# A change to a kernel

A Trainium2 kernel in raw Bass. Each change is traced through the code before it is run; then its result is given, and at the end why.

## The inputs

From the reference program:

~~~python
D_MODEL = 2048
BATCH = 1
SEQ = 256
DEPTH = 1
DEC_BATCH = 8
DEC_SEQ = 16
PAST_LEN = 128
CHUNK = 64
Q_BLOCK = 128
SPARSE_Q_BLOCK = CHUNK
MLA_HEADS = D_MODEL // 256
MLA_NOPE = 128
MLA_ROPE = 64
MLA_V = 128
KV_LORA = 512
DSA_HEADS = D_MODEL // 256
DSA_HEAD_DIM = 128
IDX_HEADS = 16
IDX_DIM = 64
TOPK_MAX = 256
N_BUCKETS = 32
MAX_DISTANCE = 128
ROPE_THETA = 10000.0
EPS = 1e-6
WIDTH_A = MLA_HEADS * MLA_V
WIDTH_B = DSA_HEADS * DSA_HEAD_DIM
MIX_WIDTH = WIDTH_A + WIDTH_B
IN_SPLITS = (MLA_HEADS * (MLA_NOPE + MLA_ROPE), KV_LORA, MLA_ROPE, WIDTH_A,
             WIDTH_B, WIDTH_B, WIDTH_B, IDX_HEADS * IDX_DIM, IDX_DIM, IDX_HEADS, WIDTH_B)
IN_WIDTH = sum(IN_SPLITS)
kernel_name = "hybrid_mla_dsa_streaming_step"
_drawn_inputs = setup_inputs
def setup_inputs(seed: int = 0) -> dict:
    key = jax.random.key(seed)
    ks = jax.random.split(key, 24)
    nrm = lambda k, shape, s=1.0: jax.random.normal(k, shape, jnp.float32) * s
    return {
        "x_prompt": nrm(ks[0], (BATCH, SEQ, D_MODEL)),
        "x_sample": nrm(ks[1], (DEC_BATCH, DEC_SEQ, D_MODEL)),
        "cache_mla_ckv": nrm(ks[2], (DEPTH, DEC_BATCH, PAST_LEN, KV_LORA)),
        "cache_mla_krope": nrm(ks[3], (DEPTH, DEC_BATCH, PAST_LEN, MLA_ROPE)),
        "cache_dsa_k": nrm(ks[4], (DEPTH, DEC_BATCH, PAST_LEN, DSA_HEADS, DSA_HEAD_DIM)),
        "cache_dsa_v": nrm(ks[5], (DEPTH, DEC_BATCH, PAST_LEN, DSA_HEADS, DSA_HEAD_DIM)),
        "cache_idx_k": nrm(ks[6], (DEPTH, DEC_BATCH, PAST_LEN, IDX_DIM)),
        "c_prompt": nrm(ks[7], (BATCH, D_MODEL)),
        "c_sample": nrm(ks[8], (DEC_BATCH, D_MODEL)),
        "w_ada": nrm(ks[9], (DEPTH, D_MODEL, 3 * D_MODEL), 0.5 * D_MODEL ** -0.5),
        "b_ada": nrm(ks[10], (DEPTH, 3 * D_MODEL), 0.02),
        "ln_gain": 1.0 + nrm(ks[11], (DEPTH, D_MODEL), 0.02),
        "w_in": nrm(ks[12], (DEPTH, D_MODEL, IN_WIDTH), D_MODEL ** -0.5),
        "mla_kv_gain": 1.0 + nrm(ks[13], (DEPTH, KV_LORA), 0.02),
        "w_uk": nrm(ks[14], (DEPTH, MLA_HEADS, MLA_NOPE, KV_LORA), KV_LORA ** -0.5),
        "w_uv": nrm(ks[15], (DEPTH, MLA_HEADS, MLA_V, KV_LORA), KV_LORA ** -0.5),
        "rel_bias": nrm(ks[16], (N_BUCKETS, DSA_HEADS), 0.5),
        "out_gain_a": 1.0 + nrm(ks[17], (DEPTH, WIDTH_A), 0.02),
        "out_gain_b": 1.0 + nrm(ks[18], (DEPTH, WIDTH_B), 0.02),
        "w_out": nrm(ks[19], (DEPTH, MIX_WIDTH, D_MODEL), MIX_WIDTH ** -0.5),
        "final_gain": 1.0 + nrm(ks[20], (D_MODEL,), 0.02),
    }
def setup_inputs(seed=0):
    import zlib
    import numpy as np
    out = dict(_drawn_inputs(seed))
    spreads = {}
    factors = {'mla_kv_gain': 7.98,
     'out_gain_a': 156.158,
     'out_gain_b': 162.162,
     'final_gain': 23.331,
     'cache_mla_ckv': 8.0,
     'cache_mla_krope': 8.0}
    for name, (base, spread) in spreads.items():
        noise = np.random.default_rng([zlib.crc32(name.encode()), seed]).standard_normal(out[name].shape)
        drawn = base * np.exp(spread * noise) if base else spread * noise
        out[name] = __import__('jax').numpy.asarray(drawn.astype(out[name].dtype))
    for name, factor in factors.items():
        out[name] = (out[name] * factor).astype(out[name].dtype)
    return out
~~~

## The kernel

This version passes the check below. Parts that the changes do not touch are left out, as marked.

~~~python
from contextlib import ExitStack
import numpy as np
import concourse.bass as bass
from concourse import mybir
F32 = mybir.dt.float32
F32R = mybir.dt.float32r
ALU = mybir.AluOpType
ACT = mybir.ActivationFunctionType
AX = mybir.AxisListType
P = 128
D = 2048
KT = D // P
NT = 3
TOK = NT * P
SEQ, DB, DS, PAST = 256, 8, 16, 128
HEADS, HD, ROPE, LORA = 8, 128, 64, 512
CB = LORA // P
IH, IE = 16, 64
NKEY = PAST + DS
# ... lines 20 to 29 left out
NDELTA = 2 * SEQ
# ... lines 31 to 35 left out
NPB = 5
GL = 4
MQ = 4
def chunks():
# ... lines 40 to 44 left out
    for kind in ("qi", "qb", "gb"):
        out += [(kind, j, 4, 2) for j in range(4)]
    out += [("gate", r, 1, 1) for r in range(2)]
    out += [("wo", c, 2, NT) for c in range(4)]
    return out
CHUNKS = chunks()
CHUNK_OF = {ch[:2]: c for c, ch in enumerate(CHUNKS)}
def units():
# ... lines 53 to 62 left out
    ga2, gate0 = CHUNK_OF["ga", 2], CHUNK_OF["gate", 0]
# ... lines 64 to 66 left out
    gate = of("gate", 0) + of("gate", 1)
    for n, u in enumerate(dense):
        out.append(u)
        if CHUNKS[u[0]][0] in ("qi", "qb") and u[1] % 2:
            out += [gate.pop(0), gate.pop(0)]
# ... lines 72 to 74 left out
UNITS = units()
FIRST_UNIT = {ch[:2]: UNITS.index((c, 0)) for c, ch in enumerate(CHUNKS)}
def rings():
    slots, before, counts, last = [], [], [0, 0], {}
    for u, (c, _) in enumerate(UNITS):
# ... lines 80 to 83 left out
        before.append(last.get(slot))
        last[slot] = u
    return slots, before
# ... lines 87 to 92 left out
        at = order.index(u)
# ... lines 94 to 97 left out
WHOLE = ("ada", "gate")
SPLIT_UNITS = [u for u, (c, _) in enumerate(UNITS) if CHUNKS[c][0] not in WHOLE]
SPLIT_OF = {u: n for n, u in enumerate(SPLIT_UNITS)}
W3_UNITS = [UNITS.index((CHUNK_OF["wo", 3], k)) for k in range(KT // 2)]
GB3_UNITS = [UNITS.index((CHUNK_OF["gb", 3], k)) for k in range(KT // 4)]
LAST_UNIT = {ch[:2]: UNITS.index((c, KT // ch[2] - 1)) for c, ch in enumerate(CHUNKS)}
# ... lines 104 to 107 left out
def banks():
    out, before, ring = [], [], 0
    for kind, j, _, nb in CHUNKS:
        if kind == "ada":
            mine = [NPB]
        elif kind == "gate":
            mine = [4]
        elif (kind, j) == ("ga", 0):
            mine = [3, 4]
# ... lines 117 to 125 stand in the diff
                ring += nb
        before.append([sum(x.count(b) for x in out) for b in mine])
        out.append(mine)
    return out, before
BANKS, BEFORE = banks()
STEP_BANKS = {
    "gains": "S", "bias": "O", "xT": "T", "xS": "S", "rb": "S", "modT": "O", "ckT": "T", "kiT": "S", "qrT": "T", "qrsT": "TO",
    "kn": "O", "vm": "O", "mp": "S", "mt": "T", "mv": "O", "ql": "O", "ss": "S", "sp": "S", "so": "O", "oa": "O", "ysq": "O",
    "ip": "ST", "is": "ST", "iacc": "O", "kl": "TO", "dp": "S", "dt": "T", "dv": "O",
    "ds": "S", "dsp": "S", "dso": "O", "dsoT": "T", "dsn": "O",
}
ROUNDS = [(2, 0, 3), (2, 3, 2)] + [(1, 3 * n, 3) for n in range(2)] + [(1, 6, 2)]
ROUNDS += [(0, 3 * n, 3) for n in range(2)] + [(0, 6, 2)]
def plan():
    rows = [[] for _ in UNITS]
    def put(u, *steps):
        rows[u] += steps
    def run(u, kind, n, stride=1):
        for i in range(n):
            rows[u + stride * i].append((kind, i))
# ... lines 146 to 148 left out
    run(1, "xT", 6, 2)
    run(2, "xS", 6, 2)
    put(13, ("gains", 0))
    for q in range(4):
        u = LAST_UNIT["ada", q]
        put(u, ("modT", q))
        for kind in ("h", "hl"):
            put(u, (kind, 2 * q), (kind, 2 * q + 1))
    u = LAST_UNIT["ada", 3]
    put(u + 4, ("ld_const", 0))
    put(u + 4, ("bias", 0))
    put(u + 8, ("bias_rd", 0))
    put(u + 5, ("ld_kvg", 0))
    for n in range(CB):
# ... lines 163 to 169 stand in the diff
    run(u + 1, "rq", NT)
    run(u + 2, "qrT", 2)
    put(u + 4, ("qrsT", 0))
    u += 5
    for h in range(HEADS + 1):
        if h < HEADS:
            put(max(u + h - 4, LAST_UNIT["m1", 0] + 5), ("ld_ukT", h))
        if h:
            put(u + h, ("kn", h - 1))
    run(u + HEADS + 1, "vm", 4)
    u = max(u + HEADS + 5, LAST_UNIT["qn", 3] + 1)
    for h in range(HEADS + 2):
        for kind, lag in (("mp", 0), ("mt", 1), ("mv", 2)):
            if 0 <= h - lag < HEADS:
                put(u + h, (kind, h - lag))
    put(u, ("ld_krc", 0))
    for n in range(HEADS):
        put(u + HEADS + n // 2, ("ld_uk", n))
    u += HEADS + 2
    run(u, "ql", HEADS)
    put(u, ("krc", 0))
    u += HEADS
# ... lines 192 to 210 stand in the diff
    put(u + 8, ("ysq", 0))
    put(u + 6, ("kic", 0))
    u = max(u + 9, LAST_UNIT["ga", 3] + 2)
    for i in range(8):
# ... lines 215 to 221 stand in the diff
    for i in range(9):
        if i:
            put(u + i, ("iacc", i - 1))
        if i < 8:
            put(u + i, ("is", i))
    u += 8
    run(u, "tk", len(ROUNDS), 2)
# ... lines 229 to 238 stand in the diff
    for n in range(DB + 3):
        for kind, lag in (("dsoT", 3), ("dsp", 1), ("dso", 2), ("ds", 0), ("ks", -1)):
            if 0 <= n - lag < DB and (kind, n - lag) != ("ks", 0):
# ... lines 242 to 255 stand in the diff
                put(u + h, (kind, h - lag))
    u += HEADS + 2
    put(u + 1, ("ld_res", 0))
    for i in range(8):
        put(max(u - 7 + i, u - 5), ("osq", 8 + i))
    put(u + 1, ("ysq", 1))
    for i in range(8):
        v = max(u + 2 + i // 2, LAST_UNIT["gb", i // 2] + (6 if i >= 6 else 2))
# ... lines 264 to 270 stand in the diff
        put(max(w0 + 1, v - 2 + (i >= 6)) + i // 2, ("yh", 8 + i))
    put(max(w0, u + 1), ("ld_gate", 0), ("ld_fgain", 0))
    return rows
PLAN = plan()
def uses():
    count, table = {"S": 0, "T": 0, "O": 0}, {}
    for row in PLAN:
        for kind, i in row:
            for bank in STEP_BANKS.get(kind, ""):
                if kind == "iacc" and i:
# ... lines 281 to 286 left out
INDEX_PARTS = [(1, 0, 2, 0), (1, 4, 2, 1), (0, 0, 4, 1), (1, 8, 2, 2), (1, 12, 2, 3), (0, 8, 4, 3)]
def unit_cols(kind):
    return {"m0": 320, "m1": 336, "ada": 1024, "gate": 1024}.get(kind, 512 if kind in ("ckv", "kb", "vb", "wo") else 256)
def packed_units(w_ada, w_in, w_out):
    w_ada, w_in, w_out = (w.reshape(KT, P, -1).transpose(1, 0, 2) for w in (w_ada, w_in, w_out))
    col0 = {"ckv": CKV0, "kb": KB0, "vb": VB0, "ga": GA0, "qi": QI0, "gb": GB0, "qb": QB0}
    out = np.zeros((len(UNITS), P, UCOL), np.float32)
    for u, (c, k) in enumerate(UNITS):
        kind, j, per, _ = CHUNKS[c]
        n = unit_cols(kind)
        ks = slice(per * k, per * (k + 1))
        dst = out[u, :, 0:per * n].reshape(P, per, n)
        if kind == "ada":
            for a in range(2):
                dst[:, :, 512 * a:512 * (a + 1)] = w_ada[:, ks, a * D + 512 * j:a * D + 512 * (j + 1)]
        elif kind == "gate":
            dst[:] = w_ada[:, ks, 2 * D + 1024 * j:2 * D + 1024 * (j + 1)]
        elif kind == "wo":
            dst[:] = w_out[:, ks, 512 * j:512 * (j + 1)]
        elif kind in ("m0", "m1"):
            for h in range(4):
                c0 = QA0 + 192 * (h + 4 * (kind == "m1")) + P
                dst[:, :, ROPE * h:ROPE * (h + 1)] = w_in[:, ks, c0:c0 + ROPE]
            c0 = KR0 if kind == "m0" else KI0
            dst[:, :, 256:n] = w_in[:, ks, c0:c0 + n - 256]
        elif kind == "qn":
            for h in range(2):
                c0 = QA0 + 192 * (2 * j + h)
                dst[:, :, P * h:P * (h + 1)] = w_in[:, ks, c0:c0 + P]
        else:
            dst[:] = w_in[:, ks, col0[kind] + n * j:col0[kind] + n * (j + 1)]
# ... lines 318 to 324 left out
def constants():
# ... lines 326 to 335 left out
    onehot = np.zeros((32, NDELTA), np.float32)
    delta = np.arange(NDELTA) - (SEQ - 1)
    onehot[rel_bucket(np.minimum(delta, SEQ - 1)), np.arange(NDELTA)] = 1
# ... lines 339 to 343 left out
def program(nc, i, o, ctx):
# ... lines 345 to 360 left out
    comb = fixed("comb", [P, DB, NKEY])
# ... lines 362 to 374 left out
    def at(name, kib, shape, dt=F32):
        off = u0 + int(kib * 1024)
        assert off + 4 * int(np.prod(shape[1:])) <= 229344, name
# ... lines 378 to 387 left out
    onehot = at("onehot", 89, [P, NDELTA])
    biasv = at("biasv", 91, [P, NDELTA])
# ... lines 390 to 418 left out
    wsel = at("wsel", 0, [P, DB, 2, P])
# ... lines 420 to 441 left out
    hankel = at("hankel", 62, [P, HEADS, SEQ])
    corner = at("corner", 60.5, [P, 2, P])
    vp = at("vp", 28, [P, 2, HEADS * HD])
    o_bT = at("o_bT", 16, [P, HEADS, TOK])
    kcT = [at("kcT0", 28, [P, HEADS, NKEY]), at("kcT1", 61.5, [P, HEADS, NKEY])]
    vcs = [at("vc0", 42, [P, HEADS * HD]), at("vc1", 66, [P, HEADS * HD])]
    vs = at("vs", 12, [P, HEADS * HD])
    dsoS = at("dsoS", 94, [P, 2 * P])
    znew = at("znew", 33, [P, DB, P])
# ... lines 451 to 460 stand in the diff
    gtmp = at("gtmp", 52, [P, NT, 512])
    sqf = at("sqf", 62, [P, 512])
    w_hx = [at("w_hx0", 16, [P, UCOL], F32R)] + [at(f"w_hx{n}", 78 + 4 * n, [P, UCOL], F32R) for n in range(1, 4)]
    ps = [nc.alloc_psum_tensor(f"proj{n}", [P, 512], F32) for n in range(NPB)]
    bank = {n: nc.alloc_psum_tensor(f"bank{n}", [P, 512], F32) for n in "STO"}
    ps += [bank["O"], bank["S"], bank["T"]]
    bias_d = nc.dram_tensor("bias_scratch", [HEADS, NDELTA], F32).ap()
    skew_d = nc.dram_tensor("bias_rows_scratch", [HEADS, P, NDELTA], F32).ap()
# ... lines 469 to 473 left out
    def sem(name):
        if name not in sems:
            sems[name] = ctx.enter_context(nc.semaphore(name))
        return sems[name]
    raw_loaded = [sem(f"raw_loaded{n}") for n in range(RAW + ARAW)]
    hi_ready, lo_ready, unit_used = sem("hi_ready"), sem("lo_ready"), sem("unit_used")
    proj_free = [sem(f"proj_free{n}") for n in range(NPB + 3)]
# ... lines 481 to 492 left out
    landed = [16 * sum(SLOT[v] == SLOT[u] for v in range(u + 1)) for u in range(len(UNITS))]
# ... lines 494 to 507 left out
    def filled(eng, kind, n, b=None):
        b = b or STEP_BANKS[kind][-1]
        eng.wait_ge(full[b], USES[kind, n, b] + 1)
    def emptied(eng, kind, n, b=None):
        b = b or STEP_BANKS[kind][-1]
        eng.wait_ge(free[b], USES[kind, n, b] + 1)
    def moved(eng, kind, j):
        c = CHUNK_OF[kind, j]
        for b, before in zip(BANKS[c], BEFORE[c]):
            eng.wait_ge(proj_free[b], before + 1)
    staged = [ch[:2] for ch in CHUNKS if ch[0] in ("kb", "ga", "vb", "gb")]
    staged_count = {ch: 16 * sum(2 if x[0] in ("kb", "vb") else 1 for x in staged[:n + 1]) for n, ch in
# ... lines 520 to 525 left out
    def _(sp):
        sp.dma_start(c_rows[:, 0, :], i["c_sample"].rearrange("j (k p) -> (j k) p", p=P)).then_inc(sem("c_in"), 16)
        sp.dma_start(c_rows[0:KT, 1, :], i["c_prompt"].rearrange("j (k p) -> (j k) p", p=P)).then_inc(sem("c_in"), 16)
        sp.dma_start(eye[:], i["c_eye"]).then_inc(sem("eye_in"), 16)
        for t in range(NT):
            sp.dma_start(x_sb[:, t, :], x_rows[0][:, t] if t < 2 else x_rows[1]).then_inc(sem(f"x_in{t}"), 16)
        for u in LOADS:
            c, k = UNITS[u]
            kind, j, per, _ = CHUNKS[c]
            slot = SLOT[u]
            if SLOT_BEFORE[u] is not None:
                sp.wait_ge(unit_used, SLOT_BEFORE[u] + 1)
            w = per * unit_cols(kind)
            sp.dma_start(raw_of(u)[:, 0:w], i["units"][u, :, 0:w]).then_inc(raw_loaded[slot], 16)
        for t in range(NT):
            rows = out_rows["y"][0][:, t] if t < 2 else out_rows["y"][1]
            for name, cols in (("y_lo", slice(0, D // 2)), ("y_hi", slice(D // 2, D))):
                sp.wait_ge(sem(name), t + 1)
                sp.dma_start(rows[:, cols], res[:, t, cols]).then_inc(sem("y_out"), 16)
        sp.wait_ge(sem("y_out"), 16 * 2 * NT)
    @block.gpsimd
    def _(pool):
        pool.memset(ones[:], 1.0).then_inc(sem("ones_set"), 1)
        def load(dst, src, name):
            pool.dma_start(dst, src).then_inc(sem(name), 16)
        def ld_small(_):
# ... lines 552 to 557 left out
        def ld_const(_):
# ... lines 559 to 562 left out
            for g in range(4):
                load(modA[32 * g:32 * (g + 1), :, :],
                     bass.AP(i["b_ada"].tensor, 2 * D + 256 * g, [[0, 32], [1024, 2], [1, 256]]), "gate_b_in")
        def bias(_):
            emptied(pool, "bias", 0)
            load(bias_d, biasv[0:HEADS, :], "bias_out")
        def bias_rd(_):
            pool.wait_ge(sem("bias_out"), 16)
            load(skew_d, bass.AP(bias_d.tensor, 0, [[NDELTA, HEADS], [0, P], [1, NDELTA]]), "skew_out")
        def ld_skew(_):
            pool.wait_ge(sem("skew_out"), 16)
            for h in range(HEADS):
                load(hankel_s[DS * h:DS * (h + 1), :],
                     bass.AP(skew_d.tensor, h * P * NDELTA + P - 1, [[NDELTA - 1, DS], [1, NKEY]]), "hankel_s_in")
        def ld_mask(_):
# ... lines 578 to 580 left out
            for h in range(HEADS):
                load(comb[DS * h:DS * (h + 1), :, :],
                     bass.AP(nsel_d.tensor, 0, [[NKEY, DS], [DS * NKEY, DB], [1, NKEY]]), "comb_in")
        def ckn(_):
# ... lines 585 to 587 left out
        def rk(_):
# ... lines 589 to 595 left out
            for j in range(HEADS):
                load(wcol[DS * j:DS * (j + 1), :, :],
                     bass.AP(wi_d.tensor, 2 * j, [[IH, DS], [IH * DS, DB], [1, 2]]), "wcol_in")
        def ld_kvg(_):
            filled(pool, "xT", 5)
            filled(pool, "xS", 5)
            load(kvg[:], bass.AP(i["mla_kv_gain"].tensor, 0, [[0, P], [1, LORA]]), "kvg_in")
        def ld_uvT(q):
            pool.wait_ge(unit_used, LAST_UNIT["ada", 3] + 1)
# ... lines 605 to 615 left out
        def ld_krc(_):
            filled(pool, "mp", HEADS - 1)
            load(krcT[0:ROPE, :, 0:P], i["krope_t"], "krcT_in")
        def ld_ckT(b):
            if b == 0:
                filled(pool, "ql", HEADS - 1)
            if b >= 3:
                filled(pool, "ss", b - 3)
            load(ckvcT[:, b % 3, :, 0:P], i["ckv_t"][b], f"ckvcT_in{b % 3}")
        def ld_ck(b):
            if b == 0:
                pool.wait_ge(sem("ckv_out"), 32)
            if b >= 4:
                filled(pool, "so", b - 4)
            load(ckvc[:, b % 4, :], i["cache_mla_ckv"][0, b], f"ckvc_in{b % 4}")
        def ld_cn(b):
            if b == 0:
                pool.wait_ge(sem("cnew_zero"), 1)
            if b >= 2:
                filled(pool, "so", b - 2)
            load(cnew[0:DS, b % 2, :], o["ckv_s"][0, b], f"cnew_in{b % 2}")
        def ld_kic(_):
# ... lines 638 to 640 left out
            pool.memset(wsel[:], 0.0).then_inc(sem("wsel_zero"), 1)
        def ld_g(n):
# ... lines 643 to 649 left out
                filled(pool, "dt", HEADS - 1)
            stored(pool, "ga" if n < 8 else "gb", n // 2 % 4)
            load(gate_slot(n)[0], g_d[n], gate_slot(n)[1])
        def ld_k(t):
            if t == 0:
                pool.wait_ge(sem("y_done"), 8)
                stored(pool, "kb", 1)
# ... lines 657 to 666 stand in the diff
            filled(pool, "dsp", DB - 1)
            load(vp[:], out_rows["vb"][0], "vp_in")
        def ld_kc(b):
            if b == 0:
                filled(pool, "is", DB - 1)
                filled(pool, "kl", NT - 1)
            if b >= 2:
                filled(pool, "ds", b - 2)
            load(kcT[b % 2][:, :, 0:P], i["dsa_k_t"][b], f"kcT_in{b % 2}")
        def ld_vc(b):
            if b == 0:
                stored(pool, "vb", 1)
# ... lines 679 to 688 stand in the diff
            load(res[:, 0:2, :], x_rows[0], "res_in")
            load(res[:, 2, :], x_rows[1], "res_in")
        def yh(n):
            src = o_aT if n < 8 else o_bT
            pool.wait_ge(sem("hT_hi_ready"), KT + n + 1)
            nc.gpsimd.tensor_tensor(hT_lo[:, n, :], src[:, n % 8, :], hT_hi[:, n, :].bitcast(F32),
                                    ALU.subtract).then_inc(sem("hT_ready"), 1)
        def st_gate(j):
            moved(pool, "gate", j)
# ... lines 698 to 700 left out
        def ld_gate(_):
            filled(pool, "dv", HEADS - 1)
            filled(pool, "dsn", 1)
            pool.wait_ge(gate_out, 16 * 8)
            load(gateB[:, 0, :], bass.AP(gate_d.tensor, 0, [[0, P], [1, D]]), "gateB_in")
            for b in range(DB):
                load(gateB[DS * b:DS * (b + 1), 1, :], bass.AP(gate_d.tensor, D * (b + 1), [[0, DS], [1, D]]), "gateB_in")
        def ld_fgain(_):
            stored(pool, "gb", 3)
            filled(pool, "dv", HEADS - 1)
            load(fgain[:], bass.AP(i["final_gain"].tensor, 0, [[0, P], [1, D]]), "fgain_in")
        steps = {f.__name__: f for f in (ld_small, ld_const, ld_hankel, bias, bias_rd, ld_skew, ld_mask, ckn, rk, ld_kvg, ld_uvT,
                                         ld_ukT, ld_uk, ld_krc, ld_ckT, ld_ck, ld_cn,
                                         ld_kic, ld_g, ld_k, ld_v, ld_kc, ld_vc, yh, st_gate, ld_res, ld_gate, ld_fgain)}
        for u, (c, k) in enumerate(UNITS):
            kind, j = CHUNKS[c][:2]
            if last_unit(u) and (kind, j) in staged_count:
# ... lines 718 to 722 left out
                else:
                    n = 2 * j + (8 if kind == "gb" else 0)
# ... lines 725 to 729 left out
        stored(pool, "gb", 3)
# ... lines 731 to 734 left out
    def _(act):
        chain = sem("act_chain")
        links = [0]
        def link(ins):
            links[0] += 1
            ins.then_inc(chain, 1)
            act.wait_ge(chain, links[0])
        def copy(out, in_, scale=1.0, func=ACT.Copy, **kw):
            return nc.scalar.activation(out, in_, func, scale=scale, **kw)
        def split(u):
# ... lines 745 to 752 left out
            elif n >= SPLIT:
# ... lines 754 to 756 left out
        def evict(c, u):
            kind, j, per, nb = CHUNKS[c][:4]
            act.wait_ge(unit_used, u + 1)
            if kind == "qi" and j == 0:
# ... lines 761 to 767 left out
            for n, b in enumerate(BANKS[c]):
# ... lines 769 to 773 left out
                elif kind == "ckv":
                    ins = copy(ckvn[:, n, :], src[:])
                elif kind in ("m0", "m1"):
# ... lines 777 to 779 left out
                elif kind == "qn":
                    ins = copy(qnT[:, 2 * j + n, :], src[:, 0:TOK], scale=MLA_SCALE)
                elif kind == "qb":
                    ins = copy(q_bT[:, 2 * j + n, :], src[:, 0:TOK], scale=DSA_SCALE)
                elif kind == "qi":
                    copy(q_iT[:, 2 * j + n, :], src[:, 0:SEQ])
                    ins = copy(q_isT[:, :, 2 * j + n, :], src[:, SEQ:TOK].rearrange("p (b t) -> p b t", t=DS))
                else:
                    w = 512 if nb == NT else TOK
# ... lines 789 to 802 left out
        def xr(_):
            act.wait_ge(sem("xms"), 1)
            nc.scalar.activation(stat[:, 12:15], stat[:, 8:11], ACT.Sqrt).then_inc(sem("xrms"), 1)
        def h(m):
            pair = slice(2 * m, 2 * m + 2)
            act.wait_ge(sem("mod_ready"), m // 2 + 1)
            emptied(act, "xT", 5)
            emptied(act, "xS", 5)
# ... lines 811 to 813 left out
            link(ins)
            act.wait_ge(sem("h_ready"), m + 1)
            copy(hT_hi[:, pair, :], xsT[:, pair, :]).then_inc(sem("hT_hi_ready"), 2)
        def ckn(_):
# ... lines 818 to 825 left out
        def ckT(t):
            filled(act, "ckT", t, "T")
# ... lines 828 to 876 left out
        def ss(b):
            sample_exp("ss", b)
        def ds(b):
            act.wait_ge(sem("ds_max"), b + 1)
            expo(b % 2, [(0, NKEY, 0)]).then_inc(sem("ds_exp"), 1)
        def sp(b):
            filled(act, "sp", b, "S")
# ... lines 884 to 892 left out
        def dso(b):
            filled(act, "dso", b, "O")
            if b:
                filled(act, "dsoT", b - 1)
            copy(dsoS[:], bank["O"][:, 0:2 * P]).then_inc(free["O"], 1)
        def osq_(n):
            src = o_aT if n < 8 else o_bT
            if n == 0:
                emptied(act, "oa", 1)
            if n >= 8:
                emptied(act, "dv", n - 8)
            if n == 8:
                emptied(act, "dsn", 1)
                filled(act, "dso", DB - 1)
# ... lines 907 to 923 left out
        def ip(n):
            if n:
                act.wait_ge(sem("ip_sum"), n)
# ... lines 927 to 935 left out
        def kl(t):
            filled(act, "kl", t, "T")
            copy(kT[:, 0:4, P * t:P * (t + 1)],
                 bank["T"][:].rearrange("p (h s) -> p h s", s=P)).then_inc(free["T"], 1)
        steps = {"gains": gains, "bias": bias, "xsq": xsq, "xr": xr, "h": h, "ckn": ckn, "ckT": ckT,
                 "kiT": kiT_,
                 "qrT": qrT_, "qrsT": qrsT_, "vm": vm_, "mp": mp, "mt": mt, "ss": ss, "sp": sp,
                 "osq": osq_, "ysq": ysq, "y": y, "yh": yh, "ip": ip, "is": is_, "kl": kl, "dp": dp,
                 "dt": dt,
                 "ds": ds, "dsp": dsp, "dso": dso}
# ... lines 946 to 958 left out
        for u, (c, k) in enumerate(UNITS):
            for v in splits(u):
                split(v)
            if last_unit(u) and CHUNKS[c][0] not in ("wo", "gate"):
# ... lines 963 to 984 left out
    def _(dve):
        chain = sem("dve_chain")
        links = [0]
        def link(ins):
            links[0] += 1
            ins.then_inc(chain, 1)
            dve.wait_ge(chain, links[0])
        V = nc.vector
# ... lines 993 to 1002 left out
        def xsq(t):
            dve.wait_ge(sem(f"x_in{t}"), 16)
            half = x_sb[:, t, D // 2:D]
            link(V.tensor_tensor_reduce(sqx[:, 1, :], half, half, 1.0, 0.0, ALU.mult, ALU.add,
                                        stat[:, 2 * t + 1:2 * t + 2]))
        def xr(_):
            dve.wait_ge(sem("xsq"), NT)
            sums = stat[:, 0:6].rearrange("p (t g) -> p t g", g=2)
            link(V.tensor_reduce(stat[:, 8:11], sums, AX.X, ALU.add))
            V.tensor_scalar(stat[:, 8:11], stat[:, 8:11], 1.0 / D, EPS, ALU.mult, ALU.add).then_inc(sem("xms"), 1)
            dve.wait_ge(sem("xrms"), 1)
            link(V.reciprocal(stat[:, 12:15], stat[:, 12:15]))
# ... lines 1015 to 1020 left out
        def turned(kind, n, b, i):
            t, g = i % NT, i // NT
            emptied(dve, "rb", 0)
# ... lines 1024 to 1031 left out
        def modT_(n):
            filled(dve, "modT", n)
            part = modT[:, :, MQ * n:MQ * (n + 1), :]
            emptied(dve, "gains", 0)
# ... lines 1036 to 1040 left out
            emptied(dve, "modT", n)
# ... lines 1042 to 1044 left out
        def h(m):
            dve.wait_ge(sem("mod_ready"), m // 2 + 1)
            emptied(dve, "xT", 5)
            emptied(dve, "xS", 5)
            smp = xsT[:, 2 * m:2 * m + 2, SEQ:TOK].rearrange("p k (b t) -> p k b t", t=DS)
            for a, op in ((1, ALU.mult), (0, ALU.add)):
                cols = modT[:, a, 2 * m:2 * m + 2, 1:9].unsqueeze(3).broadcast_to([P, 2, DB, DS])
                ins = V.tensor_tensor(smp, smp, cols, op)
                if a:
                    link(ins)
# ... lines 1055 to 1060 left out
        def ckn(_):
# ... lines 1062 to 1064 left out
            link(V.reciprocal(stat[:, 24:27], stat[:, 24:27]))
# ... lines 1066 to 1069 left out
        def rotate(out, src, cos, sin, w):
# ... lines 1071 to 1079 left out
            link(V.tensor_tensor(t[3], src[..., 0:32], sin, ALU.mult))
            V.tensor_tensor(out[..., 0:32], t[0], t[1], ALU.subtract)
            return V.tensor_tensor(out[..., 32:64], t[2], t[3], ALU.add)
        def rk(_):
# ... lines 1084 to 1090 left out
            link(rotate(krd[:, :, 0, :], misc[:, :, 0:ROPE], cossin[:, 0], cossin[:, 1], NT * 32))
# ... lines 1092 to 1102 left out
        def prompt_max(kind, h_, mask, between=None):
# ... lines 1104 to 1114 left out
            dve.wait_ge(sem(kind + "_exp"), h_ + 1)
            link(V.reciprocal(stat[:, 44 + 2 * e:46 + 2 * e], stat[:, 36 + 2 * e:38 + 2 * e]))
            for p0, w, s0 in ((0, P, 0), (P, 2 * P, 1)):
                ins = V.tensor_scalar(probs[:, e, p0:p0 + w], probs[:, e, p0:p0 + w],
                                      stat[:, 44 + 2 * e + s0:45 + 2 * e + s0], None, ALU.mult)
            ins.then_inc(sem(kind + "_probs"), 1)
        def mp(h_):
# ... lines 1122 to 1133 stand in the diff
            dve.wait_ge(sem("comb_in"), 16 * HEADS)
            dve.wait_ge(sem("hankel_s_in"), 16 * HEADS)
            link(V.tensor_tensor(comb[:], comb[:], hankel_s[:].unsqueeze(1).broadcast_to([P, DB, NKEY]), ALU.add))
        def mv(h_):
            filled(dve, "mv", h_, "O")
            V.tensor_copy(o_aT[:, h_, 0:SEQ], bank["O"][:, 0:SEQ]).then_inc(free["O"], 1)
        def dv(h_):
# ... lines 1141 to 1146 left out
        def krc_(_):
# ... lines 1148 to 1151 left out
        def st(b):
            if b == 0:
                V.memset(cnew[:].rearrange("p e c -> p (e c)"), 0.0).then_inc(sem("cnew_zero"), 1)
            if b >= 3:
                filled(dve, "ss", b - 3)
            V.tensor_copy(ckvcT[:, b % 3, :, P:NKEY],
                          ckvT[:, :, SEQ + DS * b:SEQ + DS * (b + 1)]).then_inc(sem("st_new"), 1)
        def sample_max(kind, b):
            filled(dve, kind, b, "S")
            e = b % 2
            if kind == "ss":
                V.tensor_reduce(stat[:, 32 + 2 * e:33 + 2 * e], bank["S"][:, 0:NKEY], AX.X, ALU.max,
                                negate=True).then_inc(sem("ss_max"), 1)
                dve.wait_ge(free["S"], USES["ss", b, "S"] + 1)
            else:
                V.tensor_tensor_reduce(probs[:, e, 0:NKEY], bank["S"][:, 0:NKEY], comb[:, b, :], 1.0, -BIG, ALU.add,
                                       ALU.max, stat[:, 40 + 2 * e:41 + 2 * e]).then_inc(free["S"], 1)
                dve.wait_ge(free["S"], USES["ds", b, "S"] + 1)
# ... lines 1170 to 1172 left out
            link(V.reciprocal(stat[:, 44 + 2 * e:45 + 2 * e], stat[:, 36 + 2 * e:37 + 2 * e]))
            scale = stat[:, 44 + 2 * e:45 + 2 * e]
            if kind == "ss":
                V.tensor_scalar(probs[:, e, 0:NKEY], probs[:, e, 0:NKEY], scale, None,
                                ALU.mult).then_inc(sem("ss_probs"), 1)
            else:
                V.tensor_scalar(probs[:, e, 0:P], probs[:, e, 0:P], scale, None, ALU.mult)
                V.tensor_scalar(znew[:, b, DS * b:DS * (b + 1)], probs[:, e, P:NKEY], scale, None,
                                ALU.mult).then_inc(sem("ds_probs"), 1)
        def ss(b):
            sample_max("ss", b)
        def ds(b):
            sample_max("ds", b)
        def so(b):
            filled(dve, "so", b, "O")
# ... lines 1188 to 1198 left out
        def ysq(g):
            emptied(dve, "ysq", g)
            link(V.reciprocal(rstds[g][:], rstds[g][:]))
        def y(n):
            src = o_aT if n < 8 else o_bT
            blk = src[:, n % 8, :]
            link(V.scalar_tensor_tensor(out=blk, in0=blk, scalar=gcol[:, KT + n:KT + n + 1], in1=rstds[n // 8][:],
# ... lines 1206 to 1208 left out
        def wsel_(_):
            dve.wait_ge(sem("wsel_zero"), 1)
            dve.wait_ge(sem("wcol_in"), 16 * HEADS)
            for b in range(DB):
                for a in range(2):
                    ins = V.tensor_scalar(wsel[:, b, a, DS * b:DS * (b + 1)], diag[:], wcol[:, b, a:a + 1], None,
                                          ALU.mult)
            ins.then_inc(sem("wsel_ready"), 1)
        def kic_(_):
            V.tensor_copy(kicT[:, :, P:NKEY],
                          kiT[:, SEQ:TOK].rearrange("p (b t) -> p b t", t=DS)).then_inc(sem("kic_new"), 1)
        def ip(n):
            if n == 0:
                V.tensor_copy(idx[:, 0, 0:P], negmask[:, 0:P])
                link(V.tensor_copy(idx[:, 1, :], negmask[:, P:3 * P]))
            t, g0, per, _ = INDEX_PARTS[n]
            w = SEQ if t else P
            for a, b in enumerate("ST"):
                emptied(dve, "ip", n, b)
                for q in range(per):
# ... lines 1229 to 1232 left out
                    if a == 0 or q < per - 1:
                        link(ins)
            ins.then_inc(sem("ip_sum"), 1)
            dve.wait_ge(sem("ip_sum"), n + 1)
        def iacc(b):
            if b == DB - 1:
                filled(dve, "iacc", b, "O")
                link(V.memset(idx[:, 2, NKEY:NKEY + PAD_S], BIG))
                V.tensor_copy(idx[:, 2, 0:NKEY], bank["O"][:, 0:NKEY]).then_inc(free["O"], 1)
                emptied(dve, "iacc", b)
        def tk(n):
            t, r0, nr = ROUNDS[n]
            w = {0: P, 1: SEQ, 2: NKEY + PAD_S}[t]
            total = (TOPK_P if t < 2 else TOPK_S + PAD_S) // 8
            for r in range(r0, r0 + nr):
                src, dst = (idx, work) if r % 2 == 0 else (work, idx)
                link(V.max(mx8[:], src[:, t, 0:w]))
                link(V.match_replace(dst[:, t, 0:w], mx8[:], src[:, t, 0:w], TAKEN))
            if r0 + nr == total:
                V.tensor_scalar(nsel[:, t, 0:w], dst[:, t, 0:w], -2.0e38, NEG, ALU.is_ge,
                                ALU.mult).then_inc(sem("nsel_ready"), 1)
        def kl(t):
# ... lines 1255 to 1267 stand in the diff
                V.tensor_copy(qbd[:, b % 2, hh, DS * (hh % 2):DS * (hh % 2 + 1)],
                              q_bT[:, hh, SEQ + DS * b:SEQ + DS * (b + 1)])
            V.tensor_copy(kcT[b % 2][:, :, P:NKEY], kT[:, :, SEQ + DS * b:SEQ + DS * (b + 1)]).then_inc(sem("ks_new"), 1)
        def dsoT(b):
            filled(dve, "dsoT", b)
            dst = o_bT[:, :, SEQ + DS * b:SEQ + DS * (b + 1)].rearrange("p (g m) t -> p m g t", m=2)
            for m in range(2):
                own = bank["T"][:, P * m:P * (m + 1)].rearrange("p (g q) -> p g q", q=32)[:, :, DS * m:DS * (m + 1)]
                ins = V.tensor_copy(dst[:, m], own)
            ins.then_inc(free["T"], 1)
        def dsn(n):
            emptied(dve, "dsoT", DB - 1)
            filled(dve, "dsn", n)
            out = o_bT[:, 4 * n:4 * n + 4, SEQ:TOK]
            V.tensor_tensor(out, out, bank["O"][:].rearrange("p (h q) -> p h q", q=P), ALU.add).then_inc(free["O"], 1)
        steps = {"h": h, "hl": hl, "dsn": dsn, "xsq": xsq, "xr": xr, "rb": rb, "xT": xT, "xS": xS, "modT": modT_, "ckn": ckn, "rk": rk, "rq": rq,
# ... lines 1284 to 1290 stand in the diff
        def last_norm(t):
            dve.wait_ge(sem("frms"), t + 1)
            rstd = stat[:, 48 + t:49 + t]
            V.reciprocal(rstd, stat[:, 56 + t:57 + t]).then_inc(sem("frstd"), 1)
            dve.wait_ge(sem("frstd"), t + 1)
            V.scalar_tensor_tensor(out=res[:, t, 1536:D], in0=res[:, t, 1536:D], scalar=rstd, in1=fgain[:, 1536:D],
                                   op0=ALU.mult, op1=ALU.mult)
# ... lines 1298 to 1301 left out
        for u, (c, k) in enumerate(UNITS):
# ... lines 1303 to 1305 left out
            if last_unit(u) and kind == "gate":
# ... lines 1307 to 1314 left out
            if kind == "wo":
# ... lines 1316 to 1337 left out
                link(ins)
                if j == 2:
                    link(V.tensor_reduce(stat[:, 52:55], ssq_y[:, :, 0:3], AX.X, ALU.add))
# ... lines 1341 to 1343 left out
    def _(pe):
# ... lines 1345 to 1349 left out
        def products(u):
            c, k = UNITS[u]
            kind, j, per, nb = CHUNKS[c]
# ... lines 1353 to 1358 left out
            def clear(n):
                if first and kind == "wo" and BANKS[c][n] == NPB + 1:
                    emptied(pe, "dp", HEADS - 1)
                if first and BEFORE[c][n]:
                    pe.wait_ge(proj_free[BANKS[c][n]], BEFORE[c][n])
            if kind == "ada" and first and j:
                emptied(pe, "modT", j - 1)
            if (kind, j) == ("ga", 1) and first:
                emptied(pe, "gains", 0)
                emptied(pe, "xT", 5)
                emptied(pe, "xS", 5)
# ... lines 1370 to 1380 left out
            elif (kind, j) == ("wo", 3):
# ... lines 1382 to 1386 left out
            elif nb == NT:
# ... lines 1388 to 1408 left out
        def last_rows(t, k):
# ... lines 1410 to 1423 left out
            elif last:
# ... lines 1425 to 1452 left out
        def ckT(t):
# ... lines 1454 to 1456 left out
            out = take("ckT", t, "T")
# ... lines 1458 to 1530 left out
        def ss(b):
# ... lines 1532 to 1537 left out
            out = take("ss", b, "S")
# ... lines 1539 to 1542 left out
        def sp(b):
            pe.wait_ge(sem("ss_probs"), b + 1)
            out = take("sp", b, "S")
            tr(out[:, P:2 * P], probs[:, b % 2, 0:P], eye[:])
            tr(out[0:DS, 2 * P:3 * P], probs[:, b % 2, P:NKEY], eye[:]).then_inc(full["S"], 1)
        def so(b):
            pe.wait_ge(free["S"], USES["sp", b, "S"] + 1)
            pe.wait_ge(sem(f"ckvc_in{b % 4}"), 16 * (b // 4 + 1))
            pe.wait_ge(sem(f"cnew_in{b % 2}"), 16 * (b // 2 + 1))
            out = take("so", b, "O")
# ... lines 1553 to 1568 left out
        def ip(n):
            t, g0, per, chunk = INDEX_PARTS[n]
            moved(pe, "qi", chunk)
# ... lines 1572 to 1580 left out
        def is_(b):
            moved(pe, "qi", 3)
# ... lines 1583 to 1590 left out
        def iacc(b):
            if b == 0:
                take("iacc", b, "O")
# ... lines 1594 to 1596 left out
            for a in range(2):
                ins = mm(bank["O"][:, 0:NKEY], wsel[:, b, a, :], rls[:, a, :], start=b == a == 0,
                         stop=b == DB - 1 and a == 1)
            ins.then_inc(full["O"] if b == DB - 1 else sem("iacc_pe"), 1)
        def kl(t):
            pe.wait_ge(sem(f"kload_in{t % 2}"), 16 * (t // 2 + 1))
            for g, b in enumerate("TO"):
                out = take("kl", t, b)
# ... lines 1605 to 1608 left out
        def dp(h_):
            if h_ == 0:
                for j in range(4):
                    moved(pe, "qb", j)
                pe.wait_ge(free["T"], USES["kl", 2, "T"] + 1)
                pe.wait_ge(free["O"], USES["kl", 2, "O"] + 1)
# ... lines 1615 to 1624 left out
        def ds(b):
            if b == 0:
                for j in range(4):
                    moved(pe, "qb", j)
            pe.wait_ge(sem("ks_new"), b + 1)
            out = take("ds", b, "S")
            pe.wait_ge(sem(f"kcT_in{b % 2}"), 16 * (b // 2 + 1))
            quads = [slice(32 * g, 32 * (g + 1)) for g in range(4)]
            for m in range(2):
                for g, r in enumerate(quads):
                    ins = mm(out[r, 0:NKEY], qbd[:, b % 2, 2 * g + m, :], kcT[b % 2][:, 2 * g + m, :], start=m == 0, stop=m == 1)
            ins.then_inc(full["S"], 1)
        def dsp(b):
            pe.wait_ge(sem("ds_probs"), b + 1)
            out = take("dsp", b, "S")
            tr(out[:, P:2 * P], probs[:, b % 2, 0:P], eye[:])
# ... lines 1641 to 1648 stand in the diff
                    r, cols = slice(32 * g, 32 * (g + 1)), slice(HD * (2 * g + m), HD * (2 * g + m + 1))
                    ins = mm(out[r, P * m:P * (m + 1)], probsT[:, b % 2, r], vc[:, cols], start=True, stop=True)
            ins.then_inc(full["O"], 1)
        def dsoT(b):
            emptied(pe, "dso", b)
            out = take("dsoT", b, "T")
            for m in range(2):
                ins = tr(out[:, P * m:P * (m + 1)], dsoS[:, P * m:P * (m + 1)], eye[:])
            ins.then_inc(full["T"], 1)
        def dsn(n):
            pe.wait_ge(sem("vs_in"), 16)
            emptied(pe, "dsp", DB - 1)
            out = take("dsn", n, "O")
# ... lines 1662 to 1666 left out
        steps = {"gains": gains, "bias": bias, "rb": rb, "xT": xT, "xS": xS, "modT": modT_, "ckT": ckT, "kiT": kiT_, "qrT": qrT_,
                 "qrsT": qrsT_, "kn": kn, "vm": vm_, "mp": mp, "mt": mt, "mv": mv, "ql": ql, "ss": ss, "sp": sp, "so": so, "oa": oa, "ysq": ysq, "ip": ip, "is": is_,
                 "iacc": iacc, "kl": kl, "dp": dp, "dt": dt, "dv": dv, "ds": ds, "dsp": dsp, "dso": dso, "dsoT": dsoT,
                 "dsn": dsn}
# ... lines 1671 to 1681 left out
_INS = ["x_prompt", "x_sample", "cache_mla_ckv", "cache_dsa_v", "c_prompt", "c_sample", "b_ada", "ln_gain",
# ... lines 1683 to 1698 left out
def kernel(**inputs):
# ... lines 1700 to 1718 left out
    return tuple(r.results[0][f"out_{name}"] for name, _ in _OUTS)
~~~

## The check

Each version is built for the chip and then run in the instruction-level simulator with its race detector on. The run must end, and the outputs must be finite and agree with the reference within bounds. A version can fail by a data race, a semaphore race, a deadlock, NaN or inf, wrong values, a read of memory that it has not written, or a refusal by the build. The simulator fills memory that was never written with NaN and refuses most reads of bytes that still belong to an earlier tile.

## Change 1, to the kernel above

~~~diff
--- before.py
+++ after.py
@@ -117,9 +117,9 @@
         elif (kind, j) == ("ga", 1):
             mine = [NPB + 1, NPB + 2]
         elif kind == "wo":
-            mine = [3, NPB + 1, 4] if j % 2 else [0, 1, 2]
-        elif nb == 2:
-            mine = [0, 1] if out[-1][0] == 2 else [2, 3]
+            mine = [2, NPB + 1, 3] if j % 2 else [0, 1, 4]
+        elif kind in ("qi", "qb", "gb"):
+            mine = [0, 1] if out[-1][0] > 1 else [2, 3]
         else:
             mine = [(ring + n) % NPB for n in range(nb)]
             if kind != "kb" or j:
@@ -163,7 +163,7 @@
         put(u + 15 + 4 * n, ("ld_uvT", n))
     u = LAST_UNIT["ckv", 0] + 1
     put(u, ("ckn", 0))
-    run(u + 1, "ckT", NT)
+    run(u + 2, "ckT", NT)
     u = LAST_UNIT["m1", 0] + 1
     put(u, ("rk", 0))
     run(u + 1, "kiT", NT)
@@ -192,19 +192,27 @@
     put(u - 1, ("ld_ckT", 0), ("ld_ck", 0), ("ld_ckT", 1), ("ld_ck", 1), ("ld_ck", 2))
     put(u + 1, ("st", 0))
     u += 2
-    for n in range(DB + 2):
-        for kind, lag in (("sp", 1), ("st", -1), ("so", 2), ("ss", 0)):
-            if 0 <= n - lag < DB and (kind, n - lag) != ("st", 0):
-                put(u + n, (kind, n - lag))
+    for n in range(DB + 3):
+        for kind, at in (("sp", 1), ("so", 3), ("ss", 0)):
+            b = n - at
+            if kind != "so" and n <= 1:
+                b += 0
+            elif kind != "so":
+                b -= 1
+            if 0 <= b < DB and not (kind == "ss" and n == 1):
+                put(u + n, (kind, b))
+        if 1 <= n < DB:
+            put(u + n, ("st", n))
         if n + 2 < DB:
-            put(u + n, ("ld_ckT", n + 2))
+            put(u + n + (n > 0), ("ld_ckT", n + 2))
         if n < DB:
-            put(u + n, ("ld_cn", n))
+            put(u + n + (n > 0), ("ld_cn", n))
         if n + 3 < DB:
-            put(u + n, ("ld_ck", n + 3))
-    u += DB + 2
+            put(u + n + (n > 0), ("ld_ck", n + 3))
+    u += DB + 3
     run(u, "oa", 2)
-    put(u + 1, ("ld_kic", 0), ("wsel", 0), ("ld_skew", 0))
+    put(u + 1, ("ld_kic", 0), ("ld_skew", 0))
+    put(u + 4, ("wsel", 0))
     u += 2
     assert u < LAST_UNIT["qi", 0]
     run(u, "osq", 8)
@@ -215,7 +223,7 @@
         put(max(u + i - 3, u - 1), ("ld_g", i))
         put(u + i, ("y", i))
     assert u + 8 < FIRST_UNIT["qb", 0]
-    u = LAST_UNIT["qi", 3] + 1
+    u = LAST_UNIT["qi", 3] + 2
     for n, v in enumerate((LAST_UNIT["qi", 0] + 2, LAST_UNIT["qi", 1] + 2, LAST_UNIT["qi", 1] + 4,
                            LAST_UNIT["qi", 2] + 2, u + 8, u + 9)):
         put(v, ("ip", n))
@@ -229,10 +237,11 @@
     put(u + 2 * len(ROUNDS) - 1, ("ld_mask", 0))
     put(u + 2 * len(ROUNDS) + 2, ("comb", 0))
     put(u - 7, ("ld_k", 0), ("ld_k", 1))
-    put(u + 1, ("kl", 0))
-    put(u + 2, ("kl", 1), ("ld_k", 2))
-    put(u + 4, ("kl", 2))
-    u = max(u + 2 * len(ROUNDS) + 3, LAST_UNIT["gate", 1] - 1)
+    put(u + 2, ("kl", 0))
+    put(u + 3, ("kl", 1), ("ld_k", 2))
+    put(u + 5, ("kl", 2))
+    u = max(u + 2 * len(ROUNDS) + 3, LAST_UNIT["gate", 1])
+    put(u - 5, ("kz", 0))
     put(u - 1, ("ld_kc", 0), ("ld_kc", 1), ("ld_vc", 0))
     put(u, ("ks", 0))
     u += 1
@@ -242,14 +251,14 @@
                 put(u + n, (kind, n - lag))
         if n + 2 < DB:
             put(u + n, ("ld_kc", n + 2))
-        if n == DB - 2:
-            put(u + n, ("ld_hankel", 0))
         if n + 1 < DB:
             put(u + n, ("ld_vc", n + 1))
     u += DB + 1
+    put(u - 2, ("ld_hankel", 0))
     put(u - 1, ("ld_v", 0))
+    put(u, ("ld_hankel", 1))
     put(u + 3, ("st_gate", 0), ("st_gate", 1))
-    run(u + 3, "dsn", 2)
+    run(u + 2, "dsn", 2)
     for h in range(HEADS + 2):
         for kind, lag in (("dp", 0), ("dt", 1), ("dv", 2)):
             if 0 <= h - lag < HEADS:
@@ -264,7 +273,7 @@
         put(u, ("ld_g", 8 + i))
         put(v, ("y", 8 + i))
     w0 = FIRST_UNIT["wo", 0]
-    assert v < w0 + 8
+    assert v <= w0 + 8
     for i in range(8):
         put(GB3_UNITS[i // 4] + 1 + i % 4 // 2, ("yh", i))
     for i in range(8):
@@ -451,10 +460,6 @@
     pnew = [at("pnew0", 37, [P, HEADS // 2, P]),
             nc.alloc_sbuf_tensor_at("pnew1", [P, HEADS // 2, P], F32, offset=cossin_at)]
     qbd = at("qbd", 58, [P, 2, HEADS, 2 * DS])
-    def value_slot(b):
-        return 1 if b in (1, 3, 5) else 0
-    def value_loads(b):
-        return 16 * sum(value_slot(n) == value_slot(b) for n in range(b + 1))
     res = at("res", 28, [P, NT, D])
     gateB = at("gateB", 0, [P, 2, D])
     fgain = at("fgain", 74, [P, D])
@@ -657,10 +662,10 @@
             if t >= 2:
                 filled(pool, "kl", t - 2)
             load(kload[:, t % 2, :], out_rows["kb"][0][:, t] if t < 2 else out_rows["kb"][1], f"kload_in{t % 2}")
-        def ld_hankel(_):
-            filled(pool, "ds", DB - 1)
-            filled(pool, "dso", 5)
-            load(hankel[:], bass.AP(skew_d.tensor, P - 1, [[NDELTA - 1, P], [P * NDELTA, HEADS], [1, SEQ]]), "hankel_in")
+        def ld_hankel(g):
+            filled(pool, *(("dso", DB - 1) if g else ("ds", DB - 1)))
+            load(hankel[:, 4 * g:4 * g + 4, :], bass.AP(skew_d.tensor, 4 * g * P * NDELTA + P - 1,
+                                                        [[NDELTA - 1, P], [P * NDELTA, 4], [1, SEQ]]), f"hankel_in{g}")
         def ld_v(_):
             stored(pool, "vb", 1)
             filled(pool, "ds", DB - 1)
@@ -679,10 +684,9 @@
                 pool.wait_ge(sem("nsel_ready"), NT)
                 filled(pool, "is", DB - 1)
                 load(vs[:], out_rows["vb"][1], "vs_in")
-            before = [n for n in range(b) if value_slot(n) == value_slot(b)]
-            if before:
-                filled(pool, "dso", before[-1])
-            load(vcs[value_slot(b)][:], i["cache_dsa_v"][0, b].rearrange("s h d -> s (h d)"), f"vc_in{value_slot(b)}")
+            if b >= 2:
+                filled(pool, "dso", b - 2)
+            load(vcs[b % 2][:], i["cache_dsa_v"][0, b].rearrange("s h d -> s (h d)"), f"vc_in{b % 2}")
         def ld_res(_):
             filled(pool, "dv", HEADS - 1)
             pool.wait_ge(sem("sq_summed"), 14)
@@ -1122,12 +1126,13 @@
             prompt_max("mp", h_, lambda p0, w: negmask[:, p0:p0 + w])
         def masked_bias(h_):
             if h_ < HEADS:
+                if h_ % 4 == 0:
+                    dve.wait_ge(sem(f"hankel_in{h_ // 4}"), 16)
                 link(V.tensor_tensor(corner[:, h_ % 2, :], hankel[:, h_, P:SEQ], nsel[:, 0, 0:P], ALU.add))
                 link(V.tensor_tensor(hankel[:, h_, :], hankel[:, h_, :], nsel[:, 1, :], ALU.add))
         def dp(h_):
             if h_ == 0:
                 dve.wait_ge(sem("nsel_ready"), NT)
-                dve.wait_ge(sem("hankel_in"), 16)
                 masked_bias(0)
             prompt_max("dp", h_, lambda p0, w: corner[:, h_ % 2, :] if p0 == 0 else hankel[:, h_, :], masked_bias)
         def comb_(_):
@@ -1255,13 +1260,14 @@
             filled(dve, "kl", t, "O")
             V.tensor_copy(kT[:, 4:8, P * t:P * (t + 1)],
                           bank["O"][:].rearrange("p (h s) -> p h s", s=P)).then_inc(free["O"], 1)
+        def kz(_):
+            emptied(dve, "iacc", DB - 1)
+            dve.wait_ge(sem("ip_sum"), len(INDEX_PARTS))
+            V.memset(znew[:], 0.0)
+            link(V.memset(qbd[:], 0.0))
         def ks(b):
             if b == 0:
-                emptied(dve, "iacc", DB - 1)
-                dve.wait_ge(sem("ip_sum"), len(INDEX_PARTS))
                 moved(dve, "qb", 3)
-                V.memset(znew[:], 0.0)
-                link(V.memset(qbd[:], 0.0))
             if b >= 2:
                 filled(dve, "ds", b - 2)
             for hh in range(HEADS):
@@ -1284,7 +1290,7 @@
                  "kn": kn, "mp": mp, "dp": dp, "mv": mv, "dv": dv, "ql": ql, "krc": krc_, "st": st, "ss": ss, "ds": ds,
                  "so": so, "oa": oa, "osq": osq_, "ysq": ysq, "y": y, "wsel": wsel_, "kic": kic_, "ip": ip,
                  "iacc": iacc,
-                 "tk": tk, "comb": comb_, "kl": kl, "ks": ks, "dsoT": dsoT}
+                 "tk": tk, "comb": comb_, "kl": kl, "kz": kz, "ks": ks, "dsoT": dsoT}
         link(V.memset(stat[:], 0.0))
         V.memset(stat[:, 62:63], EPS).then_inc(sem("stat_set"), 1)
         V.memset(cs[:], 0.0).then_inc(sem("cs_zero"), 1)
@@ -1641,8 +1647,8 @@
             tr(out[:, 2 * P:3 * P], znew[:, b, :], eye[:]).then_inc(full["S"], 1)
         def dso(b):
             emptied(pe, "dsp", b)
-            vc = vcs[value_slot(b)]
-            pe.wait_ge(sem(f"vc_in{value_slot(b)}"), value_loads(b))
+            vc = vcs[b % 2]
+            pe.wait_ge(sem(f"vc_in{b % 2}"), 16 * (b // 2 + 1))
             out = take("dso", b, "O")
             for m in range(2):
                 for g in range(4):
~~~

### Trace

1. The diff, hunk by hunk.
- `banks()`: `wo` takes [2, 6, 3] or [0, 1, 4]. Alternating pairs now apply only to `qi`, `qb`, `gb`, so any other two-bank chunk that no earlier branch takes reaches the ring.
- `ckT` starts one unit later.
- The sample loop (`ss`, `sp`, `so`, `st`, `ld_ckT`, `ld_cn`, `ld_ck`) gets DB + 3 rows and new lags. `wsel` moves to u + 4.
- The index phase starts at `LAST_UNIT["qi", 3] + 2`.
- `kl` moves one row later against its `u`. A new step `kz` comes before `ks`.
- `ld_hankel` is split in two halves, and `dsn` moves one row earlier against its `u`.
- The assert becomes `v <= w0 + 8`.
- `value_slot` and `value_loads` go; values use `b % 2`.
- `masked_bias` waits on `hankel_in0` and `hankel_in1`; the memsets of `znew` and `qbd` move into `kz`.

2. Banks. Does a new pairing lose an ordering? `before.append([sum(x.count(b) for x in out) for b in mine])` is computed from the new lists, and `clear` waits `proj_free[...]` for exactly that count. Bank 6 keeps `emptied(pe, "dp", HEADS - 1)`, and it stays the middle entry for odd `wo`. A pair that repeats a bank only stalls, where the earlier chunk's last unit comes first on TensorE. The printed lines close it; hidden users of bank numbers cannot be checked.

3. `ckT` one unit later keeps its order and its `filled` and take indices, since USES is recounted from PLAN. Closed.

4. The sample loop, run by hand with DB = 8. For `sp`, `at` is 1; for `ss` it is 0; for `so` it is 3. For kinds other than `so`, rows with n > 1 subtract one more.
- n = 0: `sp` gives b = -1, nothing; `ss` gives 0, put at u.
- n = 1: `sp` gives b = 0 and `b += 0`, so ("sp", 0) is put at u + 1. `ss` is excluded. ("st", 1) is put.
- n = 2: `sp` gives 2 - 1 = 1, then `b -= 1` gives 0, so ("sp", 0) is put again, at u + 2. `ss` gives 1.
- n = 3: `sp` 1, `so` 0, `ss` 2.
- n = 8: `sp` 6, `so` 5, `ss` 7.
- n = 9: `sp` 7. n = 10: `so` 7.
Thus `ss` and `so` occur once for each b, but `sp` occurs nine times, with b = 0 twice. The only exclusion is `not (kind == "ss" and n == 1)`, which does not touch `sp`.

5. Is the second ("sp", 0) dropped somewhere? `put` does `rows[u] += steps`, a plain list append. The old loop explicitly excluded ("st", 0), and the `ks` loop still excludes ("ks", 0), because those steps are put separately; that agrees with no removal of duplicates. Printed code shows none.

6. What does the duplicate do to bank S? `STEP_BANKS` has "ss": "S" and "sp": "S". Let c be the index of ss(0). `uses()` walks PLAN rows: ss(0) is c, the first sp(0) is c + 1, the second sp(0) is c + 2, then ss(1) is c + 3, as `sp` precedes `ss` in the row. USES is keyed by (kind, i, bank), so there is one value for both sp(0) steps. The assignment lies in left-out lines; an ordinary store leaves the later value, c + 2.
TensorE at the first sp(0): `take("sp", 0, "S")`. Its body is left out, but `filled` waits `full >= USES + 1` and `emptied` waits `free >= USES + 1`, so an owner of index k needs `free >= k`. That needs free[S] >= c + 2, while only ss(0) has been released, giving c + 1. The missing increment is the release of the first sp(0).
ScalarE at sp(0): `filled(act, "sp", b, "S")` needs full[S] >= c + 3. Full is c + 1 after ss(0), c + 2 if the first sp(0) ran, and c + 3 only after the second. Even if TensorE's first take passed, the second take could not be released by ScalarE, which still waits for c + 3. Each engine runs its own stream in order, so both stop.

7. Could a hidden rule that keeps the first index save it? Then both sp(0) steps have c + 1. The second take passes once the first is released by nobody new, writes the bank again, and the second ScalarE wait at c + 2 is already met. That would be an unordered access rather than a clean run. Neither reading leaves the step harmless.

8. Remaining places, briefly. Hankel: `hankel` is 62 to 70 KiB; heads 0 to 3 lie on 62 to 66, over `kcT1` (61.5 to 66), and heads 4 to 7 on 66 to 70, over `vc1`. Half 0 waits `filled` ds 7 and half 1 waits dso 7, the last readers. `masked_bias` waits for each half at h = 0 and 4. Closed.

9. Values: b = 6 takes slot 0 after dso(4), b = 7 slot 1 after dso(5). The waits are 16, 16, 32, ..., 64, and each slot receives four loads of 16. Closed.

10. `kz`: if the chunk order holds, it sits five rows before `LAST_UNIT["gate", 1]`, after all `tk` rows. It keeps the `iacc` and `ip_sum` waits, and `ks` keeps `moved(dve, "qb", 3)` for `q_bT`. `link` covers the last memset, in stream order before `ks`. `wsel` later still raises `wsel_ready`, for which its reader waits.

11. Weighing. The second sp(0) is certain on every schedule, and it breaks the one-to-one match of use index and semaphore count early in the sample phase. The expected first failure is TensorE waiting on free[S] and ScalarE on full[S] for ever. The other suspicions close on printed lines, apart from asserts on unit positions that cannot be formed.

Verdict before the run: it deadlocks (chance of passing: 4 in 100).

### Result

The version deadlocked.

~~~text
DeadlockException: Deadlock detected!
simulate(): machine quiescent with 23 timeline(s) still parked — deadlock:
  core 0 I-1527: parked on SemWait { wait: SyncWait { sync_type: semaphore, id: 127, ant_name: Some("bank_S_full"), wait_mode: sem_ge_imm, wait_value: Some(22), wait_reg: None }, receive_overhead_ns: 8 }
  core 0 I-2740: parked on SemWait { wait: SyncWait { sync_type: semaphore, id: 116, ant_name: Some("hi_ready"), wait_mode: sem_ge_imm, wait_value: Some(84), wait_reg: None }, receive_overhead_ns: 7 }
[cut]
~~~

## Trying a fix

Steps 4 and 6 found it: `sp(0)` is put twice. `bank_S_full` at 22 fits step 6's `c + 3` for `c` = 19 (likely); the cut message names no engine. One put must go; dropping row 1's gives every `sp(b)` row `b + 2`.

~~~diff
--- before.py
+++ after.py
@@ -200,5 +200,5 @@
             elif kind != "so":
                 b -= 1
-            if 0 <= b < DB and not (kind == "ss" and n == 1):
+            if 0 <= b < DB and n != 1:
                 put(u + n, (kind, b))
         if 1 <= n < DB:
~~~

Row 1 now puts no `sp` or `ss`; `so` has b = -2 there. So `ss(b)` for b ≥ 1, `sp(b)` and `so(b)` stand on rows b + 1, b + 2 and b + 3, once each, and bank S alternates `ss`, `sp` again. The loads and `st` still precede their users, and no row count changes. What remains is a fault hidden behind the early stop, in the bank lists or the early memsets of `kz`, whose neighbours are partly left out. Chance of passing: 85 in 100.

The patched version passed the check.

The pass confirms that the duplicate was the fault and that no other one in change 1 fails this check; the patched version was not run on a chip. The patch cures it: `n != 1` removes one extra step, adds no wait and keeps the new schedule. It gives up only the `sp(0)` on row 1. Excluding n = 2 for `sp` would serve as well by the printed rows. The try's `c` = 19 rests on the left-out `rb` count.

## Why change 1 failed

The deciding rule is the code's: one PLAN entry per (kind, i) pair, since USES is keyed by (kind, i, bank) and the semaphores count each use. The old loop kept it because `n - lag` gives each b at most once per kind; for `st` it starts at 1, and ("st", 0) is put separately. A chip would hang too (not run): the Trainium skill page on debugging hangs lists unsatisfiable semaphore waits as a cause.

The trace in hindsight. The forecast was right, and step 4 decided it by running the rows by hand; the patched version drops one of the two puts it found and passes.

Step 6 rested on the left-out lines of `uses()` and `take`; TensorE's exact wait is not printed. The exclusions of ("st", 0) and ("ks", 0) that step 5 cites never act, since a lag of -1 starts both kinds at b = 1, so they say nothing about how duplicates are treated. Step 7's alternative, keeping the first index, is unlikely: by its own account no wait would park, yet the run deadlocked.

Step 10's "after all `tk` rows" is guaranteed only as the last `tk` row or later: 16 + 3 - 5 = 14, the offset of the last `tk`, after which `kz` is appended. Its "five rows before `LAST_UNIT["gate", 1]`" holds only where the `max` takes that unit.

The trace named no second fault, and the run of the patched version showed none.

To carry over. When a change rewrites the row offsets of a generated step plan, list every (kind, index) pair it emits and confirm each appears exactly once, because a use table keyed by that pair gives a duplicate one shared semaphore count.
